# A change to a kernel

A Trainium2 kernel in Tile for eight cores. Each change is traced through the code before it is run; then its result is given, and at the end why.

## The inputs

From the reference program:

~~~python
D_MODEL = 1024
BATCH = 1
SEQ = 1024
DEPTH = 1
D_MIX = D_MODEL
HEAD_DIM = 64
D_ATTN = D_MIX // 2
N_Q_HEADS = D_ATTN // HEAD_DIM
N_KV_HEADS = 2
Q_PER_KV = N_Q_HEADS // N_KV_HEADS
WINDOW = 128
BLOCK = WINDOW
D_SSM = D_MIX - D_ATTN
SSM_GROUP = 16
N_SSM_GROUPS = D_SSM // SSM_GROUP
STATE = 64
D_KV = N_KV_HEADS * HEAD_DIM
D_IN = D_ATTN + 2 * D_KV + D_SSM
D_FF = ((8 * D_MODEL // 3 + 127) // 128) * 128
N_MOD = 9
EPS = 1e-6
kernel_name = "hybrid_swa_sinks_s5_macaron_sandwich_adaln"
~~~

The reference program's inputs, by name, type and shape, before any split over the cores:

~~~text
x: bfloat16 [1, 1024, 1024]
c: bfloat16 [1, 1024]
w_ada: bfloat16 [1, 1024, 9216]
b_ada: bfloat16 [1, 9216]
g_pre_ff1: bfloat16 [1, 1024]
g_post_ff1: bfloat16 [1, 1024]
w1_gate: bfloat16 [1, 1024, 2816]
w1_up: bfloat16 [1, 1024, 2816]
w1_down: bfloat16 [1, 2816, 1024]
g_pre_mix: bfloat16 [1, 1024]
g_post_mix: bfloat16 [1, 1024]
w_in: bfloat16 [1, 1024, 1280]
attn_sinks: bfloat16 [1, 8]
ssm_a_re: bfloat16 [1, 32, 64]
ssm_a_im: bfloat16 [1, 32, 64]
ssm_log_step: bfloat16 [1, 32]
ssm_b_re: bfloat16 [1, 32, 64, 16]
ssm_b_im: bfloat16 [1, 32, 64, 16]
ssm_c_re: bfloat16 [1, 32, 16, 64]
ssm_c_im: bfloat16 [1, 32, 16, 64]
ssm_d: bfloat16 [1, 512]
ssm_w_glu: bfloat16 [1, 512, 512]
ssm_b_glu: bfloat16 [1, 512]
g_attn_out: bfloat16 [1, 512]
g_ssm_out: bfloat16 [1, 512]
w_out: bfloat16 [1, 1024, 1024]
g_pre_ff2: bfloat16 [1, 1024]
g_post_ff2: bfloat16 [1, 1024]
w2_gate: bfloat16 [1, 1024, 2816]
w2_up: bfloat16 [1, 1024, 2816]
w2_down: bfloat16 [1, 2816, 1024]
~~~

## The kernel

This version passes the check below. Parts that the changes do not touch are left out, as marked.

~~~python
import numpy as np
import ml_dtypes
from concourse import bass, mybir
from concourse.libnrt import (
    PhysicalAddress,
    get_dma_mask_from_physical,
    logical_to_physical_core_id,
)
BF = mybir.dt.bfloat16
F32 = mybir.dt.float32
ACT = mybir.ActivationFunctionType
ALU = mybir.AluOpType
AX = mybir.AxisListType
ET = mybir.EngineType
EPS = 1e-6
# ... lines 16 to 42 left out
def _constants():
    bf = ml_dtypes.bfloat16
    ident = np.eye(128, dtype=np.float32)
# ... lines 46 to 49 left out
    selu = np.zeros((16, 8, 128), np.float32)
    for tj in range(8):
        for h in range(16):
            selu[h, tj, tj * 16 + h] = 1.0
    selu = selu.reshape(16, 1024).astype(bf)
# ... lines 55 to 58 left out
    bias = np.zeros((128, 8, 256), np.float32)
# ... lines 60 to 62 left out
    bias = bias.reshape(128, 2048).astype(bf)
# ... lines 64 to 71 left out
def _phys(rank_global, node):
    return logical_to_physical_core_id(rank_global, node & 1, trn_type="TRN2")
# ... lines 74 to 76 left out
def _kernel(tc, ins, outs):
    nc = tc.nc
    V, S, G, PE, SP = nc.vector, nc.scalar, nc.gpsimd, nc.tensor, nc.sync
# ... lines 80 to 85 left out
    def after(inst, dep):
        tc.add_manual_dep(
            inst.ins, dep.ins.name,
            mybir.DependencyInfo(mybir.DependencyClass.Sync, mybir.DependencyReason.DATA),
            reason="throttle",
        )
        return inst
    with (
        tc.tile_pool(name="const", bufs=1) as cp,
        tc.tile_pool(name="wts", bufs=11) as wp,
        tc.tile_pool(name="work", bufs=1) as sb,
        tc.tile_pool(name="psum", bufs=8, space=bass.MemoryType.PSUM) as pp,
    ):
        def psum():
            return pp.tile([128, 512], F32, tag="ps", name="ps")
        def flat(t):
            return t[:].rearrange("p a b -> p (a b)")
        adar1 = cp.tile([128, 128], BF, name="adar1")
        adar2 = cp.tile([128, 4, 128], BF, name="adar2")
        recv = cp.tile([128, 1024], BF, name="recv")
        kvp = cp.tile([128, 256], BF, name="kvp")
        rcv16 = cp.tile([48, 8, 512], BF, name="rcv16")
        urcv = rcv16[0:16]
        yrcv = rcv16[32:48]
        h3 = cp.tile([128, 2, 8, 128], BF, name="h3")
        x_own = cp.tile([128, 1024], BF, name="x_own")
# ... lines 112 to 114 left out
        S.dma_start(out=csb[:], in_=ins["c"].rearrange("o p -> p o"), allow_slow_non_contiguous=True)
        S.dma_start(out=w_ada[0][:, 0:2048], in_=ins["w_ada"][0][:, 0:2048])
        for arm in tc.SwitchCoreId([ET.SP], n=512):
# ... lines 118 to 121 left out
        cbf = cp.tile([128, 144], BF, name="cbf")
        S.dma_start(out=cbf[:], in_=d_small[:])
        ident = cbf[:, 0:128]
        sel16 = cbf[:, 128:144]
        g1r = cp.tile([8, 128], BF, name="g1r")
        S.dma_start(out=g1r[:], in_=ins["g_pre_ff1"][0].rearrange("(j c) -> j c", c=128))
        badar = cp.tile([16, 5, 128], BF, name="badar")
        V.memset(badar[:], 0.0)
        cc_cm = tc.collective(
            replica_groups=[list(range(8))],
            sems=8,
            shared_outs=[adar1[:], adar2[:], recv[:], kvp[:], rcv16[:], h3[:]],
        )
        with cc_cm as cc:
            (s_ada1, s_ada2, s_f1, s_kv, s_u, s_y, s_h3, s_f2) = cc.sems
            def p2p(dst_rank_of, o_ap, i_ap, sem, n_eng=16):
                for arm in tc.SwitchCoreId([ET.Pool], n=512):
                    lg = int(arm.logical)
                    base, me = lg - lg % 8, lg % 8
# ... lines 141 to 147 left out
                    cc.remote_dma(
                        o_ap, i_ap, remote_sem=sem,
# ... lines 150 to 172 left out
            def load_gu(pref, ci, dep=None):
                c0, n = CHUNKS[ci]
                tiles = []
                for nm in ("gate", "up"):
                    t = wp.tile([128, 8, n], BF, tag="w", name=f"w{nm}")
                    wdma(t[:], ins[f"{pref}_{nm}"][0, :, c0 : c0 + n].rearrange("(k p) n -> p k n", p=128), dep)
                    tiles.append(t)
                return tiles
            def load_dn(pref, ci, dep=None):
                f0, n = DCHUNKS[ci]
                t = wp.tile([128, 4, 1024], BF, tag="w", name="wdn")
                wdma(t[:, 0:n, :],
                     ins[f"{pref}_down"][0, f0 * 128 : (f0 + n) * 128, :].rearrange("(f p) n -> p f n", p=128), dep)
                return t
            w1gu = [load_gu("w1", 0)]
            eps_t = cp.tile([128, 1], F32, name="eps_t")
            V.memset(eps_t[:], EPS)
            cwin = cp.tile([128, 31], BF, name="cwin")
            V.memset(cwin[:], 0.0)
            adas2 = cp.tile([16, 4, 128], BF, name="adas2")
# ... lines 193 to 198 stand in the diff
                nst[0] += 1
                return st[:, nst[0] - 1 : nst[0]]
            cact = cp.tile([128, 2], F32, name="cact")
            S.activation(cact[:, 0:1], csb[:], ACT.Tanh, scale=0.5)
            V.tensor_scalar(cact[:, 1:2], cact[:, 0:1], 1.0, 0.5, ALU.add, ALU.mult)
            V.tensor_tensor(cwin[:, 15:16], cact[:, 1:2], csb[:], ALU.mult)
            def ada_group(ps_ap, g, n):
                for j in range(n):
                    col = (g * 16 + j) * 128
# ... lines 208 to 215 left out
            cc.remote_dma_broadcast_einops(adar1[:], adas1[:], remote_sem=s_ada1, repeat="R j c -> S (R j) c")
            cc.wait_inc(s_ada1, 16, acquire=[adar1[:]])
# ... lines 218 to 228 left out
            stu = wp.tile([128, 8, 512], BF, tag="w", name="stu")
# ... lines 230 to 232 left out
            wkg = wp.tile([128, 4096], BF, tag="w", name="wkg")
# ... lines 234 to 236 left out
            wdma(w_glu, ins["ssm_w_glu"][0].rearrange("(k p) n -> p k n", p=128))
            w_o = []
            for hf in range(2):
                t = wp.tile([128, 4, 1024], BF, tag="w", name="w_o")
                wdma(t[:], ins["w_out"][0, hf * 512 : hf * 512 + 512, :].rearrange("(k p) n -> p k n", p=128))
# ... lines 242 to 247 stand in the diff
                if nm != "g_pre_ff1":
                    G.dma_start(out=rows[r0 : r0 + n, :], in_=ins[nm][0].rearrange("(j c) -> j c", c=128))
                r0 += n
            for nm in ("ssm_a_re", "ssm_a_im"):
                G.dma_start(out=rows[r0 : r0 + 4, :].rearrange("g (t p) -> g t p", t=2),
                            in_=ins[nm][0].unsqueeze(1).to_broadcast([4, 2, 64]))
# ... lines 254 to 261 left out
            for hf, (na, nb) in enumerate((("ssm_b_re", "ssm_b_im"), ("ssm_b_im", "ssm_b_re"))):
                for k, nm in enumerate((na, nb)):
                    G.dma_start(out=bst[k * 64 : k * 64 + 64, hf],
                                in_=ins[nm][0].rearrange("g p h -> p g h"))
            cst = cp.tile([64, 2, 128], BF, name="cst")
            for hf, (na, nb) in enumerate((("ssm_c_re", "ssm_c_im"), ("ssm_c_im", "ssm_c_re"))):
# ... lines 268 to 278 stand in the diff
            G.dma_start(out=selu[:].rearrange("p a b -> p (a b)"), in_=d_selu[:])
            biast = cp.tile([128, 8, 256], BF, name="biast")
# ... lines 281 to 302 stand in the diff
            a1 = cp.tile([128, 8], F32, name="a1")
            sh1 = cp.tile([128, 8], F32, name="sh1")
            gv1 = cp.tile([128, 8], F32, name="gv1")
            ps = psum()
            PE.matmul(ps[:, 16:24], lhsT=g1r[:], rhs=cbf[0:8, 0:8], start=True, stop=True)
# ... lines 308 to 311 left out
            def modulate_T(xb, dg, dst_of_k, a_t, sh_t):
                for hf in range(2):
                    ps = psum()
                    for kk in range(4):
                        k = hf * 4 + kk
                        PE.matmul(ps[:, kk * 128 : kk * 128 + 128], lhsT=xb[:, k * 128 : k * 128 + 128],
                                  rhs=dg[:], start=True, stop=True)
# ... lines 319 to 325 stand in the diff
                            S.activation(dst_of_k(k), src, ACT.Identity,
                                         scale=a_t[:, k : k + 1], bias=sh_t[:, k : k + 1])
# ... lines 328 to 333 stand in the diff
                    ci, mi = MT_OF[m]
                    ps = psum()
                    for b in range(2):
                        for k in range(8):
                            PE.matmul(ps[:, b * 256 : b * 256 + 256],
                                      lhsT=wgu[ci][b][:, k, mi * 128 : mi * 128 + 128],
                                      rhs=hT[:, :, k, :], start=(k == 0), stop=(k == 7))
                    th = sb.tile([128, 256], F32, tag="th", name="th", bufs=2)
# ... lines 342 to 348 stand in the diff
            def ff_dn(act, wdn, tt, hf, stop=True):
                ps = psum()
                for f in range(11):
                    PE.matmul(ps[:], lhsT=act[:, f, tt * 128 : tt * 128 + 128],
                              rhs=wdn[f // 4][:, f % 4, hf * 512 : hf * 512 + 512],
                              start=(f == 0), stop=(stop and f == 10))
                return ps
            HS = [slice(0, 512), slice(512, 1024)]
            def ff_down(act, wdn, sem, gaB, fill=()):
                fill = list(fill) + [None] * 4
                snd = sb.tile([128, 1024], BF, tag="snd", name="snd")
                p0 = ff_dn(act, wdn, 0, 0)
                S.copy(snd[:, 0:512], p0[:])
                if fill[0]:
                    fill[0]()
                p1 = ff_dn(act, wdn, 0, 1)
                V.tensor_copy(snd[:, 512:1024], p1[:])
                p2p(lambda me: me ^ 1, recv[:], snd[:], sem)
# ... lines 367 to 402 stand in the diff
            def filler(m):
                def add(fn):
                    fillers.setdefault(m, []).append(fn)
                    return fn
                return add
            for _g in range(1, 5):
                @filler(_g + 1)
                def _(g=_g):
# ... lines 411 to 417 stand in the diff
                    adar2[:].rearrange("p g c -> p (g c)"), adas2[:].rearrange("p g c -> p (g c)"),
                    remote_sem=s_ada2, repeat="R j f -> S (R j) f")
                cc.wait_inc(s_ada2, 16, acquire=[adar2[:]])
# ... lines 421 to 431 stand in the diff
            def _():
                ps = psum()
                mc = [mod_cols(ps, 16 * g, adar2[:, g, :]) for g in range(4)]
                for nm, gsh, osh, gsc, osc, gv in (("2", 1, 8, 2, 0, GP2), ("3", 3, 0, 3, 8, GP3)):
                    sh = cp.tile([128, 8], F32, name="sh" + nm)
                    a = cp.tile([128, 8], F32, name="a" + nm)
                    V.tensor_copy(sh[:], mc[gsh - 1][:, osh : osh + 8])
# ... lines 439 to 446 stand in the diff
                    for kk in range(4):
                        j = o + hf * 4 + kk
# ... lines 449 to 458 stand in the diff
                return cp.tile(shape, dt, name=name)
            dt_, zr, fq, t4, f8, den, l1, CR, CI = (vt(n_, P4) for n_ in
# ... lines 461 to 463 left out
            mag, LR, LI, ph, pr_, phc = (vt(n_, T17) for n_ in ("mag", "LR", "LI", "ph", "pr_", "phc"))
            SINT, COST, RT = (vt(n_, [128, 4, 128]) for n_ in ("SINT", "COST", "RT"))
# ... lines 466 to 468 left out
            CLp = vt("CLp", [128, 4, 16, 16], BF)
            CLs = vt("CLs", [128, 4, 8, 16], BF)
            W1T = vt("W1T", [128, 2, 4, 8, 16], BF)
            sgn_m = vt("sgn_m", [128, 1])
            bgl = vt("bgl", P4)
            GC = vt("GC", [128, 4, 129], BF)
            GS = vt("GS", [128, 4, 129], BF)
# ... lines 476 to 482 left out
            def _():
                ps = psum()
                PE.matmul(ps[:, 0:64], lhsT=rows[:], rhs=cbf[0:64, 0:64], start=True, stop=True)
                V.tensor_copy(vecs[:], ps[:, 0:64])
                S.activation(dt_[:], lst[:], ACT.Exp)
                V.tensor_tensor(zr[:], vecs[:, ARE : ARE + 4], dt_[:], ALU.mult)
                V.tensor_tensor(fq[:], vecs[:, AIM : AIM + 4], dt_[:], ALU.mult)
                V.tensor_scalar(fq[:], fq[:], INV_2PI, None, ALU.mult)
                V.tensor_scalar(t4[:], fq[:], MAGIC, MAGIC, ALU.add, ALU.subtract)
                V.tensor_tensor(fq[:], fq[:], t4[:], ALU.subtract)
                V.tensor_scalar(f8[:], fq[:], 8.0, None, ALU.mult)
                V.tensor_scalar(t4[:], f8[:], MAGIC, MAGIC, ALU.add, ALU.subtract)
                V.tensor_tensor(f8[:], f8[:], t4[:], ALU.subtract)
            @filler(3)
            def _():
# ... lines 498 to 515 left out
            def _():
                V.tensor_tensor(LR[:], LR[:], mag[:], ALU.mult)
                V.tensor_tensor(LI[:], LI[:], mag[:], ALU.mult)
                V.tensor_scalar(SINT[:], SINT[:], sg, None, ALU.mult)
                V.tensor_copy(RT[:], mag[:, :, 8:9].to_broadcast([128, 4, 128]))
                V.memset(RT[:, :, 0:1], 0.0)
# ... lines 522 to 572 left out
            def cprods(g):
                cprod(CLp[:, g, 7:16, :], 0, 9, g, C1, C2, ALU.add)
                cprod(CLs[:, g], 1, 8, g, C2, C1, ALU.subtract)
                cprod(W1T[:, 0, g], 9, 8, g, BB1, BB2, ALU.add)
                cprod(W1T[:, 1, g], 9, 8, g, BB2, BB1, ALU.subtract)
            for _m in (7, 8):
                @filler(_m)
                def _(m=_m):
                    cprods(m - 7)
            def run_fillers(m):
                for fn in fillers.get(m, ()):
# ... lines 584 to 633 stand in the diff
            kvo = cp.tile([128, 256], BF, name="kvo")
            ps = psum()
            for k in range(8):
                PE.matmul(ps[:, 0:128], lhsT=w_kv[:, k, 0:128], rhs=h2[:, k, :], start=(k == 0), stop=(k == 7))
            for k in range(8):
                PE.matmul(ps[:, 128:256], lhsT=h2[:, k, :], rhs=w_kv[:, k, 128:256], start=(k == 0), stop=(k == 7))
            S.copy(kvo[:], ps[:, 0:256])
            p2p(lambda me: (me + 1) % 8, kvp[:], kvo[:], s_kv, n_eng=8)
            cc.wait_inc(s_kv, 8, acquire=[kvp[:]])
            qT = cp.tile([128, 4, 128], BF, name="qT")
            ps = psum()
            for i in range(4):
                for k in range(8):
                    wv = w_q[:, k, i].rearrange("p v d -> p (v d)")
# ... lines 648 to 667 stand in the diff
            V.tensor_tensor(xr[:], psx[:], flat(COST), ALU.mult)
            V.tensor_tensor(xs[:], pss[:], flat(SINT), ALU.mult)
# ... lines 670 to 727 stand in the diff
                        PE.matmul(ps[:, (e * 2 + jb_) * 128 : (e * 2 + jb_) * 128 + 128],
# ... lines 729 to 738 stand in the diff
                for jb_, kvt in ((0, kvp), (1, kvo)):
                    PE.matmul(ps[:, h * 64 : h * 64 + 64], lhsT=pT[:, h, jb_, :],
                              rhs=kvt[:, 128 + kv * 64 : 192 + kv * 64], start=(jb_ == 0), stop=(jb_ == 1))
            at = cp.tile([128, 8, 64], BF, name="at")
            V.tensor_tensor(at[:], ps[:].rearrange("p (h d) -> p h d", h=8),
# ... lines 744 to 752 stand in the diff
                PE.matmul(ps[:, k * 128 : k * 128 + 128], lhsT=atf[:, k * 128 : k * 128 + 128], rhs=dga[:],
                          start=True, stop=True)
# ... lines 755 to 770 stand in the diff
                    PE.matmul(psg[:, o * 128 : o * 128 + 128], lhsT=w_glu[:, k, o * 128 : o * 128 + 128],
                              rhs=yT[:, k, :], start=(k == 0), stop=(k == 3))
            psm = [psum(), psum()]
            for hf in range(2):
                for k in range(4):
                    PE.matmul(psm[hf][:], lhsT=aT[:, k, :], rhs=w_o[0][:, k, HS[hf]],
                              start=(k == 0), stop=(k == 3))
            mixa = sb.tile([128, 1024], F32, tag="f", name="mixa", bufs=2)
            thg = xs[:].rearrange("p (a b) -> p a b", a=4)
# ... lines 780 to 786 stand in the diff
            V.tensor_tensor(sq[:], sT[:], sT[:], ALU.mult)
            S.copy(mixa[:, 0:512], psm[0][:])
            V.tensor_copy(mixa[:, 512:1024], psm[1][:])
            ps = psum()
            for k in range(4):
                PE.matmul(ps[:, 0:1], lhsT=sq[:, k, :], rhs=onesb[:], start=(k == 0), stop=(k == 3))
            psm = [psum(), psum()]
            for hf in range(2):
                for k in range(4):
# ... lines 796 to 840 stand in the diff
~~~

## The check

Each version is built for the chip and then run in the instruction-level simulator with its race detector on. The run must end, and the outputs must be finite and agree with the reference within bounds. A version can fail by a data race, a semaphore race, a deadlock, NaN or inf, wrong values, a read of memory that it has not written, or a refusal by the build. The simulator fills memory that was never written with NaN and refuses most reads of bytes that still belong to an earlier tile. Tile gives a tile its slot at its first write; tiles of one tag take their slots in the order in which the code first writes them, while other ready work may be reordered; a deadlock over slots is found when the kernel is built.

## Change 1, to the kernel above

~~~diff
--- before.py
+++ after.py
@@ -193,6 +193,8 @@
             V.memset(adas2[:], 0.0)
             rows = cp.tile([64, 128], BF, name="rows")
             V.memset(rows[:], 0.0)
+            gp16 = cp.tile([16, 3, 128], BF, name="gp16")
+            V.memset(gp16[:], 1.0)
             st = cp.tile([128, 40], F32, name="st")
             nst = [0]
             def stat():
@@ -242,6 +244,7 @@
                 w_o.append(t)
             w_u = wp.tile([128, 8, 4, 8, 16], BF, tag="w", name="w_u")
             w_q = wp.tile([128, 8, 4, 2, 64], BF, tag="w", name="w_q")
+            w2gu = [load_gu("w2", i) for i in range(3)]
             r0 = 0
             for nm, n in (("g_pre_ff1", 8), ("g_pre_mix", 8), ("g_pre_ff2", 8),
                           ("g_attn_out", 4), ("g_ssm_out", 4), ("ssm_b_glu", 4)):
@@ -268,11 +271,9 @@
                 for k, nm in enumerate((na, nb)):
                     G.dma_start(out=cst[:, hf, k * 64 : k * 64 + 64],
                                 in_=ins[nm][0].rearrange("g h p -> (g h) p"))
-            gpost = {}
-            gpt = wp.tile([128, 4, 1024], BF, tag="w", name="gpt")
             for gi, nm in enumerate(("g_post_ff1", "g_post_mix", "g_post_ff2")):
-                gpost[nm] = gpt[:, gi]
-                G.dma_start(out=gpost[nm], in_=ins[nm][:].to_broadcast([128, 1024]))
+                o = (0, 8, 0)[gi]
+                G.dma_start(out=gp16[o : o + 8, gi, :], in_=ins[nm][0].rearrange("(j c) -> j c", c=128))
             sinkb = cp.tile([128, 8], BF, name="sinkb")
             G.dma_start(out=sinkb[:], in_=ins["attn_sinks"][:].to_broadcast([128, 8]))
             selu = cp.tile([16, 8, 128], BF, name="selu")
@@ -281,22 +282,36 @@
             G.dma_start(out=biast[:].rearrange("p a b -> p (a b)"), in_=d_bias[:])
             junk = sb.tile([128, 1024], BF, tag="junk", name="junk")
             rw = cp.tile([128, 4], F32, name="rw")
-            def rstd_of(src, dst, scale=1.0, mul=1.0):
-                S.activation(rw[:, 0:1], src, ACT.Ln, scale=scale, bias=eps_t[:])
-                S.activation(dst, rw[:, 0:1], ACT.Exp, scale=-0.5)
+            I32 = mybir.dt.int32
+            ri = cp.tile([128, 4], I32, name="ri")
+            def newton(y, v, t, dst, c):
+                V.tensor_scalar(t, y, y, v, ALU.mult, ALU.mult)
+                V.scalar_tensor_tensor(dst, t, -c, y, ALU.add, ALU.mult)
+            def rstd_bits(src, dst, col=0, scale=1.0):
+                v, y, t = vn[:, 3 * col : 3 * col + 1], vn[:, 3 * col + 1 : 3 * col + 2], vn[:, 3 * col + 2 : 3 * col + 3]
+                V.tensor_scalar(v, src, scale, EPS, ALU.mult, ALU.add)
+                V.tensor_scalar(ri[:, col : col + 1], v.bitcast(I32), 1, None, ALU.logical_shift_right)
+                V.tensor_scalar(y.bitcast(I32), ri[:, col : col + 1], -1.0, 1597463007.0, ALU.mult, ALU.add)
+                newton(y, v, t, y, 3.0)
+                newton(y, v, t, dst, 12.0)
+            vn = cp.tile([128, 12], F32, name="vn")
+            def rstd_act(v, dst):
+                S.activation(rw[:, 2:3], v, ACT.Abs_reciprocal_sqrt)
+                newton(rw[:, 2:3], v, rw[:, 3:4], dst, 3.0)
             def warm(func):
                 S.activation(rw[:, 1:2], eps_t[:], func)
-            def diag_of(r_ap):
+            def diag_of(r_ap, f):
                 dg = sb.tile([128, 128], BF, tag="diag", name="diag", bufs=2)
-                V.tensor_scalar(dg[:], ident, r_ap, None, ALU.mult)
+                V.tensor_scalar(dg[:], ident, r_ap, f, ALU.mult, ALU.mult)
                 return dg
             dgs = []
+            sx = []
             for i, xt in enumerate((x_own, x_par)):
                 a, b = stat(), stat()
                 S.activation(junk[:], xt[:], ACT.Square, scale=1.0 / 32.0, accum_out=a)
-                rstd_of(a, b)
-                dgs.append(diag_of(b))
-            warm(ACT.Tanh)
+                rstd_bits(a, b, i)
+                dgs.append(diag_of(b, 0.0625))
+                sx.append(a)
             def mod_cols(ps, col, src):
                 PE.matmul(ps[:, col : col + 16], lhsT=src, rhs=sel16, start=True, stop=True)
                 return ps[:, col : col + 16]
@@ -319,7 +334,7 @@
                     for kk in range(4):
                         k = hf * 4 + kk
                         src = ps[:, kk * 128 : kk * 128 + 128]
-                        if kk % 2 == 0:
+                        if hf == 0:
                             V.tensor_scalar(dst_of_k(k), src, a_t[:, k : k + 1], sh_t[:, k : k + 1],
                                             ALU.mult, ALU.add)
                         else:
@@ -328,6 +343,7 @@
             h1 = cp.tile([128, 2, 8, 128], BF, name="h1")
             for i, xt in ((1, x_own), (0, x_par)):
                 modulate_T(xt, dgs[1 - i], lambda k, i=i: h1[:, i, k, :], a1, sh1)
+            last_act = [None]
             def ff_gu(hT, wgu, mid=None):
                 act = sb.tile([128, 11, 256], BF, tag="act", name="act", bufs=2)
                 for m in range(11):
@@ -342,7 +358,7 @@
                     S.activation(th[:], ps[:, 0:256], ACT.Tanh, scale=0.5)
                     t1 = sb.tile([128, 256], F32, tag="t1", name="t1", bufs=2)
                     V.scalar_tensor_tensor(t1[:], th[:], 1.0, ps[:, 0:256], ALU.add, ALU.mult)
-                    V.tensor_tensor(act[:, m, :], t1[:], ps[:, 256:512], ALU.mult)
+                    last_act[0] = V.tensor_tensor(act[:, m, :], t1[:], ps[:, 256:512], ALU.mult)
                     if mid is not None:
                         mid(m)
                 return act
@@ -367,36 +383,53 @@
                 cc.wait_inc(sem, 16, acquire=[recv[:]])
                 if fill[1]:
                     fill[1]()
-                warm(ACT.Ln)
+                warm(ACT.Abs_reciprocal_sqrt)
                 own = [ff_dn(act, wdn, 1, 0, False)]
                 if fill[2]:
                     fill[2]()
-                own.append(ff_dn(act, wdn, 1, 1, False))
-                for hf in range(2):
-                    PE.matmul(own[hf][:], lhsT=ident, rhs=recv[:, HS[hf]], start=False, stop=True)
+                ps = psum()
+                for f in range(11):
+                    PE.matmul(ps[:], lhsT=act[:, f, 128:256], rhs=wdn[f // 4][:, f % 4, HS[1]],
+                              start=(f == 0), stop=False)
+                    if f == 4:
+                        PE.matmul(own[0][:], lhsT=ident, rhs=recv[:, HS[0]], start=False, stop=True)
+                PE.matmul(ps[:], lhsT=ident, rhs=recv[:, HS[1]], start=False, stop=True)
+                own.append(ps)
                 return own
-            def post_norm(srcs, sq_scale, gaB, res, x_out, xb=None):
+            def post_norm(srcs, sq_scale, gaB, res, s_res, x_out, xb=None):
                 g = sb.tile([128, 1024], F32, tag="f", name="g", bufs=2)
                 ss = [stat(), stat()]
+                sg_ = [stat(), stat()]
+                junk2 = sb.tile([128, 1024], BF, tag="snd", name="junk2")
+                sxg = [stat(), stat()]
                 for hf in range(2):
                     S.activation(junk[:, HS[hf]], srcs[hf][:], ACT.Square, scale=sq_scale, accum_out=ss[hf])
                     V.tensor_tensor(g[:, HS[hf]], srcs[hf][:], gaB[:, HS[hf]], ALU.mult)
-                r = stat()
-                V.tensor_tensor(ss[0], ss[0], ss[1], ALU.add)
-                rstd_of(ss[0], r)
-                for hf in range(2):
-                    V.scalar_tensor_tensor(x_out[:, HS[hf]], g[:, HS[hf]], r, res[:, HS[hf]], ALU.mult, ALU.add)
+                    if xb is not None:
+                        S.activation(junk[:, HS[hf]], g[:, HS[hf]], ACT.Square, scale=1.0 / 32.0, accum_out=sg_[hf])
+                        V.scalar_tensor_tensor(junk2[:, HS[hf]], g[:, HS[hf]], 1.0 / 512.0, res[:, HS[hf]],
+                                               ALU.mult, ALU.mult, accum_out=sxg[hf])
+                v, r = stat(), stat()
+                V.tensor_scalar(v, ss[0], ss[1], EPS, ALU.add, ALU.add)
+                rstd_act(v, r)
                 if xb is None:
+                    for hf in range(2):
+                        V.scalar_tensor_tensor(x_out[:, HS[hf]], g[:, HS[hf]], r, res[:, HS[hf]], ALU.mult, ALU.add)
                     return None
-                s2 = [stat(), stat()]
-                for hf in range(2):
-                    S.activation(junk[:, HS[hf]], x_out[:, HS[hf]], ACT.Square, scale=1.0 / 32.0, accum_out=s2[hf])
-                V.tensor_copy(xb[:, HS[0]], x_out[:, HS[0]])
-                V.tensor_copy(xb[:, HS[1]], x_out[:, HS[1]])
-                r2 = stat()
-                V.tensor_tensor(s2[0], s2[0], s2[1], ALU.add)
-                rstd_of(s2[0], r2)
-                return diag_of(r2)
+                w, u, ms, r2 = stat(), stat(), stat(), stat()
+                V.tensor_scalar(sg_[0], sg_[0], sg_[1], r, ALU.add, ALU.mult)
+                V.tensor_tensor(sxg[0], sxg[0], sxg[1], ALU.add)
+                V.tensor_tensor(u, sg_[0], sxg[0], ALU.add)
+                V.tensor_scalar(ms, u, r, s_res, ALU.mult, ALU.add)
+                V.tensor_scalar(w, ms, EPS, EPS, ALU.add, ALU.max)
+                V.scalar_tensor_tensor(xb[:, HS[0]], g[:, HS[0]], r, res[:, HS[0]], ALU.mult, ALU.add)
+                rstd_act(w, r2)
+                dg = diag_of(r2, -0.5)
+                V.scalar_tensor_tensor(xb[:, HS[1]], g[:, HS[1]], r, res[:, HS[1]], ALU.mult, ALU.add)
+                def later():
+                    for hf in range(2):
+                        V.scalar_tensor_tensor(x_out[:, HS[hf]], g[:, HS[hf]], r, res[:, HS[hf]], ALU.mult, ALU.add)
+                return dg, ms, later
             vecs = cp.tile([128, 64], F32, name="vecs")
             GP1, GP2, GP3, GAT, GSM, BGL, ARE, AIM, DCO = 0, 8, 16, 24, 28, 32, 36, 40, 44
             fillers = {}
@@ -411,7 +444,13 @@
                     n = 16 if g < 4 else 8
                     ps = psum()
                     ada_group(ps[0:16, 0:128], g, n)
-                    V.tensor_tensor(adas2[0:n, g - 1, :], ps[0:n, 0:128], badar[0:n, g, :], ALU.add)
+                    if g == 3:
+                        V.tensor_tensor(adas2[0:n, g - 1, :], ps[0:n, 0:128], badar[0:n, g, :], ALU.add)
+                    else:
+                        gi = {1: 0, 2: 1, 4: 2}[g]
+                        tmp = sb.tile([16, 128], F32, tag="tmp", name="tmp", bufs=2)
+                        V.tensor_tensor(tmp[0:n, :], ps[0:n, 0:128], badar[0:n, g, :], ALU.add)
+                        V.tensor_tensor(adas2[0:n, g - 1, :], tmp[0:n, :], gp16[0:n, gi, :], ALU.mult)
             @filler(5)
             def _():
                 cc.remote_dma_broadcast_einops(
@@ -421,11 +460,6 @@
                 for arm in tc.SwitchCoreId([ET.Pool], n=512):
                     if int(arm.logical) % 8 == 0:
                         G.memset(biast[:, :, 0:128], NEG)
-            for _m in range(7, 11):
-                @filler(_m)
-                def _(m=_m):
-                    for k in range((m - 7) * 2, (m - 7) * 2 + 2):
-                        S.copy(w_u[:, k], stu[:, k, :].rearrange("p (s m a) -> p m s a", s=8, m=4))
             mods = {}
             gaB = {}
             @filler(9)
@@ -439,8 +473,8 @@
                     V.scalar_tensor_tensor(a[:], mc[gsc - 1][:, osc : osc + 8], 1.0, vecs[:, gv : gv + 8],
                                            ALU.add, ALU.mult)
                     mods[nm] = (a, sh)
-            def make_gaB(nm, g, o, fac, gp):
-                t = cp.tile([128, 1024], BF, name="gaB" + nm)
+            def make_gaB(nm, g, o, fac):
+                t = sb.tile([128, 1024], BF, tag="gaB", name="gaB" + nm, bufs=2)
                 gaB[nm] = t
                 for hf in range(2):
                     ps = psum()
@@ -449,10 +483,7 @@
                         PE.matmul(ps[:, kk * 128 : kk * 128 + 128],
                                   lhsT=sel16[:, j : j + 1].to_broadcast([128, 128]),
                                   rhs=adar2[:, g - 1, :], start=True, stop=True)
-                    V.scalar_tensor_tensor(t[:, HS[hf]], ps[:], fac, gpost[gp][:, HS[hf]], ALU.mult, ALU.mult)
-            @filler(10)
-            def _():
-                make_gaB("1", 1, 0, 0.25, "g_post_ff1")
+                    S.mul(t[:, HS[hf]], ps[:], fac)
             sg = fcst[:, 145:146]
             P4 = [128, 4]
             def vt(name, shape, dt=F32):
@@ -584,50 +615,56 @@
                     fn()
             act1 = ff_gu(h1, w1gu, run_fillers)
             def fill_a():
+                make_gaB("1", 1, 0, 0.25 * -0.5)
+                for k in range(4):
+                    S.copy(w_u[:, k], stu[:, k, :].rearrange("p (s m a) -> p m s a", s=8, m=4))
+                cprods(2)
+            def fill_b():
+                for k in range(4, 8):
+                    S.copy(w_u[:, k], stu[:, k, :].rearrange("p (s m a) -> p m s a", s=8, m=4))
                 for k in range(8):
                     V.tensor_copy(w_q[:, k], stq[:, k, :].rearrange("p (v i d) -> p i v d", v=2, i=4))
-                make_gaB("2", 2, 8, 1.0, "g_post_mix")
-            def fill_b():
-                cprods(2)
                 cprods(3)
             def fill_c():
-                make_gaB("3", 4, 0, 0.25, "g_post_ff2")
+                for v in range(2):
+                    ps = psum()
+                    for g in range(4):
+                        PE.matmul(ps[:, g * 128 : g * 128 + 128],
+                                  lhsT=W1T[:, v, g].rearrange("p a b -> p (a b)"), rhs=ident, start=True, stop=True)
+                    S.copy(W1[:, v].rearrange("p a b -> p (a b)"), ps[:])
+                make_gaB("2", 2, 8, -0.5)
                 for k in range(4):
                     G.tensor_scalar(w_o[1][:, k, :], w_o[1][:, k, :], vecs[:, GSM + k : GSM + k + 1], None, ALU.mult)
+            W1 = vt("W1", [128, 2, 4, 128], BF)
             own = ff_down(act1, w1dn, s_f1, None, (fill_a, fill_b, fill_c))
             x1 = cp.tile([128, 1024], F32, name="x1")
             xb = sb.tile([128, 1024], BF, tag="xb", name="xb")
-            W1 = vt("W1", [128, 2, 4, 128], BF)
             MT = vt("MT", [128, 4, 128], BF)
-            psw = []
-            for v in range(2):
-                ps = psum()
-                psw.append(ps)
-                for g in range(4):
-                    PE.matmul(ps[:, g * 128 : g * 128 + 128],
-                              lhsT=W1T[:, v, g].rearrange("p a b -> p (a b)"), rhs=ident, start=True, stop=True)
             psmt = psum()
             for g in range(4):
                 for tj in range(8):
                     PE.matmul(psmt[:, g * 128 : g * 128 + 128],
                               lhsT=Bpad[:, g, 112 - 16 * tj : 240 - 16 * tj],
                               rhs=CLp[:, g, 7 - tj : 15 - tj, :], start=(tj == 0), stop=(tj == 7))
-            dg = post_norm(own, 1.0 / 64.0, gaB["1"], x_own, x1, xb)
+            dg, ms1, later = post_norm(own, 1.0 / 64.0, gaB["1"], x_own, sx[0], x1, xb)
             h2 = cp.tile([128, 8, 128], BF, name="h2")
             modulate_T(xb, dg, lambda k: h2[:, k, :], *mods["2"])
-            for v in range(2):
-                S.copy(W1[:, v].rearrange("p a b -> p (a b)"), psw[v][:])
-            ps = psum()
-            for m in range(4):
-                for k in range(8):
-                    wv = w_u[:, k, m].rearrange("p s a -> p (s a)")
-                    PE.matmul(ps[:, m * 128 : m * 128 + 128], lhsT=wv, rhs=h2[:, k, :],
-                              start=(k == 0), stop=(k == 7))
+            warm(ACT.Exp)
             uT = cp.tile([128, 512], BF, name="uT")
-            V.tensor_copy(uT[:, 0:256], ps[:, 0:256])
-            S.copy(uT[:, 256:512], ps[:, 256:512])
+            for hf in range(2):
+                ps = psum()
+                for m in (2 * hf, 2 * hf + 1):
+                    for k in range(8):
+                        wv = w_u[:, k, m].rearrange("p s a -> p (s a)")
+                        PE.matmul(ps[:, (m % 2) * 128 : (m % 2) * 128 + 128], lhsT=wv, rhs=h2[:, k, :],
+                                  start=(k == 0), stop=(k == 7))
+                if hf == 0:
+                    V.tensor_copy(uT[:, 0:256], ps[:, 0:256])
+                else:
+                    S.copy(uT[:, 256:512], ps[:, 0:256])
             cc.remote_dma_broadcast_einops(urcv, uT[:], remote_sem=s_u, rearrange="R (S a) f -> S a R f")
             cc.wait_inc(s_u, 16, acquire=[urcv])
+            later()
             for g in range(4):
                 V.scalar_tensor_tensor(MT[:, g, :], ident, vecs[:, DCO + g : DCO + g + 1],
                                        psmt[:, g * 128 : g * 128 + 128], ALU.mult, ALU.add)
@@ -648,20 +685,56 @@
                     PE.matmul(ps[:, i * 128 : i * 128 + 128], lhsT=wv, rhs=h2[:, k, :],
                               start=(k == 0), stop=(k == 7))
             S.mul(flat(qT), ps[:], 0.125)
-            psu = psum()
-            for m in range(4):
-                for tj in range(8):
-                    rv = urcv[:, :, m * 128 + tj : m * 128 + 128 : 8]
-                    PE.matmul(psu[:, m * 128 : m * 128 + 128], lhsT=selu[:, tj, :], rhs=rv,
-                              start=(tj == 0), stop=(tj == 7))
+            p = sb.tile([128, 8, 256], BF, tag="act", name="p", bufs=2)
+            ngm = cp.tile([128, 8], F32, name="ngm")
+            nsk = cp.tile([128, 8], F32, name="nsk")
+            den8 = cp.tile([128, 8], F32, name="den8")
+            es = cp.tile([128, 8], F32, name="es")
+            V.tensor_scalar(nsk[:], sinkb[:], -1.0, None, ALU.mult)
+            def scores_mm(hh):
+                ps = psum()
+                PE.matmul(ps[:], lhsT=ident, rhs=biast[:, hh * 2 : hh * 2 + 2, :].rearrange("p a b -> p (a b)"),
+                          start=True, stop=False)
+                for e in range(2):
+                    h = hh * 2 + e
+                    kv, i = h // 4, h % 4
+                    lo = kv * 64
+                    PE.matmul(ps[:, e * 256 + 128 : e * 256 + 256], lhsT=qT[lo : lo + 64, i, :],
+                              rhs=kvo[lo : lo + 64, 0:128], start=False, stop=False)
+                    PE.matmul(ps[:, e * 256 : e * 256 + 128], lhsT=qT[lo : lo + 64, i, :],
+                              rhs=kvp[lo : lo + 64, 0:128], start=False, stop=(e == 1))
+                return ps
+            def scores_max(hh, ps):
+                sl = slice(hh * 2, hh * 2 + 2)
+                V.tensor_reduce(ngm[:, sl], ps[:].rearrange("p (e j) -> p e j", e=2), AX.X, ALU.max, negate=True)
+                V.tensor_tensor(ngm[:, sl], ngm[:, sl], nsk[:, sl], ALU.min)
+            def scores_exp(hh, ps):
+                for e in range(2):
+                    h = hh * 2 + e
+                    S.activation(p[:, h, :], ps[:, e * 256 : e * 256 + 256], ACT.Exp,
+                                 bias=ngm[:, h : h + 1], accum_out=den8[:, h : h + 1])
             U = cp.tile([128, 4, 128], BF, name="U")
-            V.tensor_copy(flat(U)[:, 0:256], psu[:, 0:256])
-            S.copy(flat(U)[:, 256:512], psu[:, 256:512])
+            def sel_mm(hf):
+                psu = psum()
+                for m in (2 * hf, 2 * hf + 1):
+                    for tj in range(8):
+                        rv = urcv[:, :, m * 128 + tj : m * 128 + 128 : 8]
+                        PE.matmul(psu[:, (m % 2) * 128 : (m % 2) * 128 + 128], lhsT=selu[:, tj, :], rhs=rv,
+                                  start=(tj == 0), stop=(tj == 7))
+                (V.tensor_copy if hf == 0 else S.copy)(flat(U)[:, hf * 256 : hf * 256 + 256], psu[:, 0:256])
+            sps = [scores_mm(0), scores_mm(1)]
+            scores_max(0, sps[0])
+            scores_exp(0, sps[0])
+            scores_max(1, sps[1])
+            scores_exp(1, sps[1])
+            sel_mm(0)
+            sel_mm(1)
             psx, pss = psum(), psum()
             for v, p_ in ((0, psx), (1, pss)):
                 for m in range(4):
                     PE.matmul(p_[:, m * 128 : m * 128 + 128], lhsT=W1[:, v, m, :], rhs=U[:, m, :],
                               start=True, stop=True)
+            sps += [scores_mm(2), scores_mm(3)]
             xr = sb.tile([128, 512], F32, tag="xr", name="xr")
             xs = cp.tile([128, 512], F32, name="xs")
             gs = cp.tile([128, 512], F32, name="gs")
@@ -670,58 +743,24 @@
             V.tensor_tensor(xr[:], xr[:], xs[:], ALU.add)
             V.tensor_tensor_scan(gs[:], flat(RT), xr[:], 0.0, ALU.mult, ALU.add)
             gs3 = gs[:].rearrange("p (a b) -> p a b", a=4)
+            psy = psum()
             V.tensor_tensor(GC[:, :, 1:129], gs3, COST[:], ALU.mult)
             V.scalar_tensor_tensor(GS[:, :, 1:129], gs3, -1.0, SINT[:], ALU.mult, ALU.mult)
-            p = sb.tile([128, 8, 256], BF, tag="act", name="p", bufs=2)
-            mx = cp.tile([128, 8], F32, name="mx")
-            ngm = cp.tile([128, 8], F32, name="ngm")
-            den8 = cp.tile([128, 8], F32, name="den8")
-            es = cp.tile([128, 8], F32, name="es")
-            for hh in range(4):
-                ps = psum()
-                PE.matmul(ps[:], lhsT=ident, rhs=biast[:, hh * 2 : hh * 2 + 2, :].rearrange("p a b -> p (a b)"),
-                          start=True, stop=False)
-                for e in range(2):
-                    h = hh * 2 + e
-                    kv, i = h // 4, h % 4
-                    lo = kv * 64
-                    PE.matmul(ps[:, e * 256 : e * 256 + 128], lhsT=qT[lo : lo + 64, i, :],
-                              rhs=kvp[lo : lo + 64, 0:128], start=False, stop=False)
-                    PE.matmul(ps[:, e * 256 + 128 : e * 256 + 256], lhsT=qT[lo : lo + 64, i, :],
-                              rhs=kvo[lo : lo + 64, 0:128], start=False, stop=(e == 1))
-                sl = slice(hh * 2, hh * 2 + 2)
-                V.tensor_reduce(mx[:, sl], ps[:].rearrange("p (e j) -> p e j", e=2), AX.X, ALU.max)
-                V.tensor_tensor(mx[:, sl], mx[:, sl], sinkb[:, sl], ALU.max)
-                V.tensor_scalar(ngm[:, sl], mx[:, sl], -1.0, None, ALU.mult)
-                for e in range(2):
-                    h = hh * 2 + e
-                    S.activation(p[:, h, :], ps[:, e * 256 : e * 256 + 256], ACT.Exp,
-                                 bias=ngm[:, h : h + 1], accum_out=den8[:, h : h + 1])
-                if hh == 1:
-                    psy = psum()
-                    for m in range(4):
-                        o = psy[:, m * 128 : m * 128 + 128]
-                        PE.matmul(o, lhsT=MT[:, m, :], rhs=U[:, m, :], start=True, stop=False)
-                        PE.matmul(o, lhsT=CLp[:, m, 8:16, :], rhs=GC[:, m, 0:128], start=False, stop=False)
-                        PE.matmul(o, lhsT=CLs[:, m], rhs=GS[:, m, 0:128], start=False, stop=True)
-            V.tensor_tensor(es[:], sinkb[:], mx[:], ALU.subtract)
+            for hh in (2, 3):
+                scores_max(hh, sps[hh])
+                scores_exp(hh, sps[hh])
+            V.tensor_tensor(es[:], ngm[:], sinkb[:], ALU.add)
             S.activation(es[:], es[:], ACT.Exp)
+            warm(ACT.Gelu_apprx_tanh)
             V.tensor_tensor(den8[:], den8[:], es[:], ALU.add)
             V.reciprocal(den8[:], den8[:])
-            yg = cp.tile([128, 4, 128], BF, name="yg")
-            S.activation(flat(yg), psy[:], ACT.Gelu_apprx_tanh)
-            ps = psum()
             for m in range(4):
-                PE.matmul(ps[:, m * 128 : m * 128 + 128], lhsT=yg[:, m, :], rhs=ident, start=True, stop=True)
-            ysn = cp.tile([128, 8, 4, 16], BF, name="ysn")
-            ysv = ps[:].rearrange("p (m j h) -> p j m h", m=4, j=8)
-            V.tensor_copy(ysn[:, 0:4], ysv[:, 0:4])
-            S.copy(ysn[:, 4:8], ysv[:, 4:8])
-            cc.remote_dma_broadcast_einops(yrcv, ysn[:].rearrange("p a b c -> p (a b c)"),
-                                           remote_sem=s_y, rearrange="R (S a) f -> S a R f")
-            cc.wait_inc(s_y, 16, acquire=[yrcv])
+                o = psy[:, m * 128 : m * 128 + 128]
+                PE.matmul(o, lhsT=MT[:, m, :], rhs=U[:, m, :], start=True, stop=False)
+                PE.matmul(o, lhsT=CLp[:, m, 8:16, :], rhs=GC[:, m, 0:128], start=False, stop=False)
+                PE.matmul(o, lhsT=CLs[:, m], rhs=GS[:, m, 0:128], start=False, stop=True)
             pT = sb.tile([128, 8, 2, 128], BF, tag="act", name="pT", bufs=2)
-            for hh in range(4):
+            def p_transpose(hh):
                 ps = psum()
                 for e in range(2):
                     for jb_ in range(2):
@@ -729,10 +768,23 @@
                                   lhsT=p[:, hh * 2 + e, jb_ * 128 : jb_ * 128 + 128], rhs=ident,
                                   start=True, stop=True)
                 dst = pT[:, hh * 2 : hh * 2 + 2].rearrange("p a b c -> p (a b c)")
-                if hh % 2 == 0:
-                    S.copy(dst, ps[:])
-                else:
-                    V.tensor_copy(dst, ps[:])
+                (S.copy if hh % 2 else V.tensor_copy)(dst, ps[:])
+            yg = cp.tile([128, 4, 128], BF, name="yg")
+            S.activation(flat(yg), psy[:], ACT.Gelu_apprx_tanh)
+            p_transpose(0)
+            ysn = cp.tile([128, 8, 4, 16], BF, name="ysn")
+            for hf in range(2):
+                ps = psum()
+                for m in (2 * hf, 2 * hf + 1):
+                    PE.matmul(ps[:, (m % 2) * 128 : (m % 2) * 128 + 128], lhsT=yg[:, m, :], rhs=ident,
+                              start=True, stop=True)
+                ysv = ps[:, 0:256].rearrange("p (m j h) -> p j m h", m=2, j=8)
+                (V.tensor_copy if hf == 0 else S.copy)(ysn[:, :, 2 * hf : 2 * hf + 2, :], ysv)
+            cc.remote_dma_broadcast_einops(yrcv, ysn[:].rearrange("p a b c -> p (a b c)"),
+                                           remote_sem=s_y, rearrange="R (S a) f -> S a R f")
+            cc.wait_inc(s_y, 16, acquire=[yrcv])
+            for hh in range(1, 4):
+                p_transpose(hh)
             ps = psum()
             for h in range(8):
                 kv = h // 4
@@ -744,9 +796,8 @@
                             den8[:].unsqueeze(2).to_broadcast([128, 8, 64]), ALU.mult)
             sa, ra = stat(), stat()
             S.activation(junk[:, 0:512], flat(at), ACT.Square, scale=float(512.0 ** -0.5), accum_out=sa)
-            rstd_of(sa, ra)
-            warm(ACT.Tanh)
-            dga = diag_of(ra)
+            rstd_bits(sa, ra, 2)
+            dga = diag_of(ra, 0.0625)
             ps = psum()
             atf = flat(at)
             for k in range(4):
@@ -755,16 +806,16 @@
             aT = cp.tile([128, 4, 128], BF, name="aT")
             for k in range(4):
                 S.mul(aT[:, k, :], ps[:, k * 128 : k * 128 + 128], vecs[:, GAT + k : GAT + k + 1])
-            ps = psum()
-            psv = ps[:].rearrange("p (i c j) -> p i j c", i=4, j=8)
-            for tj in range(8):
-                for r in range(8):
-                    lo = (r % 2) * 64
-                    PE.matmul(psv[lo : lo + 64, r // 2, tj, :], lhsT=yrcv[:, r, tj * 64 : tj * 64 + 64],
-                              rhs=cbf[32:48, 32:48], start=True, stop=True)
             yT = cp.tile([128, 4, 128], BF, name="yT")
-            V.tensor_copy(flat(yT)[:, 0:256], ps[:, 0:256])
-            S.copy(flat(yT)[:, 256:512], ps[:, 256:512])
+            for hf in range(2):
+                ps = psum()
+                psv = ps[:, 0:256].rearrange("p (i c j) -> p i j c", i=2, j=8)
+                for tj in range(8):
+                    for r in range(4 * hf, 4 * hf + 4):
+                        lo = (r % 2) * 64
+                        PE.matmul(psv[lo : lo + 64, (r // 2) % 2, tj, :], lhsT=yrcv[:, r, tj * 64 : tj * 64 + 64],
+                                  rhs=cbf[32:48, 32:48], start=True, stop=True)
+                (V.tensor_copy if hf == 0 else S.copy)(flat(yT)[:, hf * 256 : hf * 256 + 256], ps[:, 0:256])
             psg = psum()
             for o in range(4):
                 for k in range(4):
@@ -780,7 +831,7 @@
             for o in range(4):
                 S.activation(thg[:, o, :], psg[:, o * 128 : o * 128 + 128], ACT.Tanh, scale=0.5,
                              bias=bgl[:, o : o + 1])
-            warm(ACT.Ln)
+            warm(ACT.Abs_reciprocal_sqrt)
             sT = cp.tile([128, 4, 128], BF, name="sT")
             sq = cp.tile([128, 4, 128], BF, name="sq")
             V.scalar_tensor_tensor(sT[:], thg, 1.0, yT[:], ALU.add, ALU.mult)
@@ -796,45 +847,46 @@
                     PE.matmul(psm[hf][:], lhsT=sT[:, k, :], rhs=w_o[1][:, k, HS[hf]],
                               start=(k == 0), stop=(k == 3))
             rs, rs2 = stat(), stat()
-            rstd_of(ps[:, 0:1], rs, scale=0.25 / 512.0)
-            V.tensor_scalar(rs2, rs, 0.5, None, ALU.mult)
+            rstd_bits(ps[:, 0:1], rs, 3, scale=0.25 / 512.0)
+            V.tensor_scalar(rs2, rs, 0.03125, None, ALU.mult)
             mixf = sb.tile([128, 1024], F32, tag="f", name="mixf", bufs=2)
             for hf in range(2):
                 V.scalar_tensor_tensor(mixf[:, HS[hf]], psm[hf][:], rs2, mixa[:, HS[hf]], ALU.mult, ALU.add)
             x2 = cp.tile([128, 1024], F32, name="x2")
-            dg = post_norm([mixf[:, HS[0]], mixf[:, HS[1]]], 1.0 / 32.0, gaB["2"], x1, x2, xb)
+            dg, _, later2 = post_norm([mixf[:, HS[0]], mixf[:, HS[1]]], 1.0 / 32.0, gaB["2"], x1, ms1, x2, xb)
             modulate_T(xb, dg, lambda k: h3[:, 1, k, :], *mods["3"])
             p2p(lambda me: me ^ 1, h3[:, 0], h3[:, 1], s_h3)
             cc.wait_inc(s_h3, 16, acquire=[h3[:, 0]])
             warm(ACT.Tanh)
-            w2gu = [load_gu("w2", i) for i in range(3)]
-            w2dn = [load_dn("w2", i) for i in range(3)]
-            act2 = ff_gu(h3, w2gu)
+            later2()
+            w2dn = []
+            def mid2(m):
+                if m < 3:
+                    w2dn.append(load_dn("w2", m, last_act[0]))
+                if m == 5:
+                    make_gaB("3", 4, 0, 0.25 * -0.5)
+            act2 = ff_gu(h3, w2gu, mid2)
             own = ff_down(act2, w2dn, s_f2, None)
             x3 = x_par
-            post_norm(own, 1.0 / 64.0, gaB["3"], x2, x3)
+            post_norm(own, 1.0 / 64.0, gaB["3"], x2, None, x3)
         fins = [wp.tile([128, 4, 1024], BF, tag="w", name="fin") for _ in range(2)]
         with tc.collective(
-            replica_groups=[list(range(8))], sems=1, shared_outs=[t[:] for t in fins]
+            replica_groups=[list(range(8))], sems=8, shared_outs=[t[:] for t in fins]
         ) as cc2:
-            (s_fin,) = cc2.sems
+            s_fin = cc2.sems
             for arm in tc.SwitchCoreId([ET.Pool, ET.SP], n=512):
                 lg = int(arm.logical)
                 base, me = lg - lg % 8, lg % 8
                 pd = _phys(base, arm.node_id_4)
-                cc2.remote_dma(
-                    fins[me // 4][:, me % 4, :], x3[:], remote_sem=s_fin,
-                    pid=PhysicalAddress.from_phys(pd).pnc, routing_id=arm.pa.rid,
-                    dma_engine_mask=get_dma_mask_from_physical(arm.pa.phys, pd),
-                )
-                if me == 0:
-                    tot = sum(
-                        bin(get_dma_mask_from_physical(_phys(base + q, arm.node_id_4), pd)).count("1")
-                        for q in range(8)
+                if me:
+                    cc2.remote_dma(
+                        fins[me // 4][:, me % 4, :], x3[:], remote_sem=s_fin[me],
+                        pid=PhysicalAddress.from_phys(pd).pnc, routing_id=arm.pa.rid,
+                        dma_engine_mask=get_dma_mask_from_physical(arm.pa.phys, pd),
                     )
-                    cc2.wait_inc(s_fin, tot, acquire=[t[:] for t in fins])
-                    for hf in range(2):
-                        SP.dma_start(
-                            out=out[0, hf * 512 : hf * 512 + 512, :].rearrange("(r p) d -> p r d", p=128),
-                            in_=fins[hf][:],
-                        )
+                else:
+                    SP.dma_start(out=out[0, 0:128, :], in_=x3[:])
+                    for q in (1, 2, 3, 4, 5, 6, 7):
+                        n = bin(get_dma_mask_from_physical(_phys(base + q, arm.node_id_4), pd)).count("1")
+                        cc2.wait_inc(s_fin[q], n, acquire=[fins[q // 4][:, q % 4, :]])
+                        SP.dma_start(out=out[0, q * 128 : q * 128 + 128, :], in_=fins[q // 4][:, q % 4, :])
~~~

### Trace

1. Hunks in order.
 - `gp16` [16,3,128] is added, with a memset to 1.0.
 - `w2gu` (six tiles, tag "w") is loaded right after the `w_u` and `w_q` tile() calls; `gpt` is removed and its rows go to `gp16`.
 - `rstd_of` becomes `rstd_bits` and `rstd_act`; `diag_of` gains a factor; `sx` keeps the input mean squares.
 - `modulate_T` splits engines by half; `last_act` is recorded.
 - `ff_down` interleaves its last matmuls; `post_norm` computes the next mean square algebraically.
 - The ada fillers multiply by `gp16`; `gaB` becomes a rotating tag of two.
 - The `w_u` copies move from fillers 7 to 10 into fill_a and fill_b; the W1 transposes move to fill_c.
 - Scores, selection, psy and transposes are reordered and split into halves.
 - `w2dn` loads move into `mid2`; `fins` gets one semaphore per sender.

2. Is the Newton scaling consistent? `newton(y, v, t, y, 3.0)` gives (y²v−3)y = −2y₁. The second call gives (4y₁²v−12)(−2y₁) = 16y₂, and `diag_of(b, 0.0625)` multiplies by 1/16. For `rs`, 0.03125 = 0.5/16. `rstd_act` yields −2r, matched by −0.5 in `diag_of(r2, -0.5)` and in each `make_gaB` factor. The signs and factors close.

3. Is the algebraic mean square right? With g' = −g/2 and r' = −2r, sum(g'²)/1024·r' + 2·sum(g'·res)/1024, times r', plus `s_res`, is the mean square of res + g'r'. The 1/512 is the factor 2/1024. `sx[0]` belongs to `x_own`, the residual of the first call, and `ms1` belongs to x1.

4. Do `st` and `vn` overflow? Inputs use 4 columns of `st`. The first post_norm uses 2+2+2+2+4 = 12 (16). `sa, ra` makes 18 and `rs, rs2` makes 20. The second post_norm makes 32. The third uses 8, making 40. `st` has 40 columns. `vn` with col 3 uses 9 to 11 of 12. Both fit exactly.

5. Does `gp16` put gains on the right rows? For g=1, `gi`=0 has post_ff1 in rows 0–7 and ones in 8–15. For g=2, `gi`=1 has post_mix in 8–15, where `make_gaB("2", 2, 8, -0.5)` reads, and ones below. For g=4, rows 0–7 hold post_ff2 with n=8. The memset covers every row read, and each DMA follows the memset as a tracked write.

6. PSUM accumulation: `own[0]` and the new `ps` in `ff_down` are separate banks, so neither start flag clears the other's bits. In `scores_mm` one start=True matmul covers all 512 columns before the score matmuls add. In the selection halves the column groups of one bank run one after another. The PSUM page of the Trainium skill clears bits and not data, so finished groups survive the next start.

7. Eight PSUM banks: around the scores the first writes run sps0, sps1, two selection banks, psx, pss, sps2, sps3, psy. The early ones are evacuated by `scores_exp` and the U copies, neither of which needs a later bank. No cycle appears.

8. `gaB` with two buffers: "3" is written at m=5 of ff2, after `post_norm` has read "1". It can take that slot. `junk2` shares tag "snd" with `snd`; the slot frees once the p2p send has read it.

9. Tag "w", bufs=11. Can the new order of first writes be served? Printed tiles up to the insertion are w1gu (three chunks, two each: 6), w1dn (3), `stu`, `wkg` and two `w_o`. `stq` is also staged, and its tile line is left out (lines 230 to 232, beside `stu`). `wkg` has 4096 columns, which `w_kv` (8×256) and `w_glu` (4×512) fill, so `stq` [128,8,512] is not inside it. Its shape is that of a "w" tile. Any `w_ada` tiles are finished by the ada fillers.

10. Order of first writes: `w_u` and `w_q` are called before `w2gu`, but their first writes are `S.copy(w_u[:, k], ...)` in fill_a and `V.tensor_copy(w_q[:, k], ...)` in fill_b. The `w2gu` DMAs stand earlier in the code, so all six w2gu tiles must get slots before `w_u`.

11. Running the slots: after `ff_gu` releases the six w1gu tiles, w1dn (3), stu, stq, wkg and w_o (2) hold 8. Three w2gu tiles take slots 9 to 11. The other three wait for w1dn, which the down matmuls can release, since those need `act`, `recv` and w1dn only and may run ahead of the blocked copies. Then stu, stq, wkg, two w_o and six w2gu make 11 of 11.

12. Which of these frees a slot for `w_u`? `stu` is released by the copies into `w_u` itself. `stq` is released by the copies into `w_q`, whose first write comes after that of `w_u`. `wkg` holds `w_glu`, read with `yT`, which depends on U, on uT and so on `w_u`. Both `w_o` tiles are read behind that chain: `w_o[0]` with `aT`, needing qT and `w_q`; `w_o[1]` with sT. The w2gu tiles are read in `ff_gu(h3, w2gu, mid2)`, last of all. Every holder waits for `w_u`, and `w_u` waits for a holder.

13. Did the earlier order have the same trouble? Before, w2gu was first written at the end. At filler 7 the holders were w1gu[2] (2), w1dn (3), stu, stq, wkg, w_o (2) and gpt, 11 in all. The pair in w1gu[2] frees after m=10 without needing `w_u`. That order drains; the new one does not.

14. How sensitive is the count? If `stq` lay in another pool, ten would be held, `w_u` would take the eleventh slot, and `w_q` would follow into the slot of `stu`. The cycle therefore rests on one unprinted line, though the printed shapes point to "w".

15. Final exchange: each sender raises its own `s_fin[me]`, and rank 0 waits with that sender's mask count before storing that block. Rank 0 stores `x3` directly. No increment is shared, so no semaphore race arises.

16. Weighing: the arithmetic, PSUM use and exchanges close. The first failure forecast is the slot cycle on tag "w", which should be met when the kernel is built, on any schedule that keeps the order of first writes. The reservation is the unprinted pool of `stq`.

Verdict before the run: it deadlocks (chance of passing: 35 in 100).

### Result

The version deadlocked.

~~~text
concourse.bass_interp.DeadlockException: Deadlock detected!
Tile wup_1361 (needed by I-1362, InstDMACopy from kernel.py::166) is waiting for a slot of tag 'w' of pool 'wts' (bufs=11); all of that tag's slots are held by stq_1344, stu_1342, w_o_1349, w_o_1351, wdn_1336, wdn_1338, wdn_1340, wgate_1355, wgate_1359, wkg_1346, wup_1357.
If the tiles on a line above must be live at the same time, raise bufs= for their tag or give some of them another tag.
Core 0, ins I-1364, InstDMACopy from kernel.py::166 deadlocked waiting for instruction I-1362, InstDMACopy from kernel.py::166 to start in instruction I-1364
Core 0, ins I-1366, InstDMACopy from kernel.py::166 deadlocked waiting for instruction I-1362, InstDMACopy from kernel.py::166 to complete in instruction I-1366
Core 0, ins I-2018, InstTensorCopy from kernel.py::620 deadlocked waiting for instruction I-1366, InstDMACopy from kernel.py::166 to start in instruction I-2018
Core 0, ins I-2019, InstTensorCopy from kernel.py::620 deadlocked waiting for instruction I-1366, InstDMACopy from kernel.py::166 to start in instruction I-2019
Core 0, ins I-2019, InstTensorCopy from kernel.py::620 deadlocked waiting for instruction I-2018, InstTensorCopy from kernel.py::620 to start in instruction I-2019
Core 0, ins I-2020, InstTensorCopy from kernel.py::620 deadlocked waiting for instruction I-2019, InstTensorCopy from kernel.py::620 to start in instruction I-2020
Core 0, ins I-2021, InstTensorCopy from kernel.py::620 deadlocked waiting for instruction I-1366, 
~~~

## Trying a fix

Steps 10 to 12 found it: the w2gu loads precede w_u and w_q in first writes. Three got slots, wup_1361 waits, and the line 620 copies wait for I-1366. Step 11's release of the three wdn tiles did not come. All six loads belong after both copies.

~~~diff
--- before.py
+++ after.py
@@ -245,5 +245,4 @@
             w_u = wp.tile([128, 8, 4, 8, 16], BF, tag="w", name="w_u")
             w_q = wp.tile([128, 8, 4, 2, 64], BF, tag="w", name="w_q")
-            w2gu = [load_gu("w2", i) for i in range(3)]
             r0 = 0
             for nm, n in (("g_pre_ff1", 8), ("g_pre_mix", 8), ("g_pre_ff2", 8),
@@ -638,4 +637,5 @@
             W1 = vt("W1", [128, 2, 4, 128], BF)
             own = ff_down(act1, w1dn, s_f1, None, (fill_a, fill_b, fill_c))
+            w2gu = [load_gu("w2", i) for i in range(3)]
             x1 = cp.tile([128, 1024], F32, name="x1")
             xb = sb.tile([128, 1024], BF, tag="xb", name="xb")
~~~

When w_u is written, w1dn, stu, stq, wkg and two w_o hold eight slots, so w_u and w_q make ten. Once stu, stq and w1dn free, five remain and six w2gu tiles fill exactly 11, still ahead of the mix. The w2dn loads follow the readers of wkg, w_o, w_u and w_q. The chief risk is a value or race fault elsewhere in the large change, which the deadlock hid. Chance of passing: 77 in 100.

The patched version was refused by the build.

~~~text
ValueError: After the barrier signal I-5073 (kernel.py:873), a core can reach the end of the program without waiting for the barrier (by arm 4 of any switch_core_id). On that path, issue one of the tc.collective's transfers or signals, or call its wait_entry_barrier.
~~~

### A second try, on top of the first

The run shows the slot deadlock gone: the build now gets to a second fault, which the deadlock hid. The message says that after barrier signal I-5073 a core can end without waiting for the barrier, by arm 4. In the last switch, change 1 put cc2.remote_dma under if me:. Seven ranks of eight send; rank 0 takes the else arm, with one direct store, seven wait_inc calls and seven more stores. wait_inc only declares counts, so nothing there waits for the barrier. Arm 4 is likely a rank 0 core, since every other arm has a transfer. A repair has to give rank 0 a transfer, a signal or the barrier wait. Its self-send, as in the passing version, does so on s_fin[0], and its block is then stored from fins. The first collective has transfers on every core.

~~~diff
--- before.py
+++ after.py
@@ -879,13 +879,11 @@
                 base, me = lg - lg % 8, lg % 8
                 pd = _phys(base, arm.node_id_4)
-                if me:
-                    cc2.remote_dma(
-                        fins[me // 4][:, me % 4, :], x3[:], remote_sem=s_fin[me],
-                        pid=PhysicalAddress.from_phys(pd).pnc, routing_id=arm.pa.rid,
-                        dma_engine_mask=get_dma_mask_from_physical(arm.pa.phys, pd),
-                    )
-                else:
-                    SP.dma_start(out=out[0, 0:128, :], in_=x3[:])
-                    for q in (1, 2, 3, 4, 5, 6, 7):
+                cc2.remote_dma(
+                    fins[me // 4][:, me % 4, :], x3[:], remote_sem=s_fin[me],
+                    pid=PhysicalAddress.from_phys(pd).pnc, routing_id=arm.pa.rid,
+                    dma_engine_mask=get_dma_mask_from_physical(arm.pa.phys, pd),
+                )
+                if me == 0:
+                    for q in range(8):
                         n = bin(get_dma_mask_from_physical(_phys(base + q, arm.node_id_4), pd)).count("1")
                         cc2.wait_inc(s_fin[q], n, acquire=[fins[q // 4][:, q % 4, :]])
~~~

Every arm now issues a transfer, so no path should skip the barrier. Rank 0 announces all eight counts, each from its sender's mask, and each store waits for its own block, so s_fin[0] gains no uncounted increment. The self-send stood in the passing version. What remains is a numerical or race fault elsewhere in the change, since the simulator has not yet run it to the end. Chance of passing: 77 in 100.

The patched version passed the check.

The pass confirms both repairs: the w2gu loads after `ff_down` cured the slot cycle, since the run between stopped at another fault, and rank 0's self-send closed the path that missed the barrier. Arm 4 is a rank 0 core, since every arm of another rank has a transfer. The patch gives up the early w2gu loads and rank 0's direct store of `x3`, now sent through `fins`. The patched version was not run on a chip.

## Why change 1 failed

Two rules decide it. A tile of tag "w" gets its slot at its first write, and same-tag first writes keep code order; a tile() call reserves nothing. In the earlier kernel the w2 loads stood after the `h3` exchange, behind the copies into `w_u` and `w_q`.

The second fault sat behind the first. By every arm of a switch_core_id, a core has to wait for a collective's entry barrier before the program ends. A transfer or signal brings that wait, and so does an explicit call; the build's message names these. `cc2.wait_inc` by default executes nothing, so it does not count. Before the change `cc2.remote_dma` stood outside `if me == 0:`, so rank 0 sent too and had its wait. Under `if me:` it lost it.

On a chip. The build stops while the instructions are being ordered, so no program exists and nothing reaches a chip.

The trace in hindsight. The forecast was right, by the real cause. Steps 10 and 12 decided it. The message settles the doubt of steps 9 and 14: `stq_1344` holds a slot of tag 'w', so the guess from its shape held. The end of step 11 is false: it has the down matmuls release `w1dn`, so that all six w2gu tiles get slots, but the message stops with the three `wdn` still held and the fourth w2 tile waiting. The printed part of the message does not show what kept the `wdn` tiles. The cycle does not rest on that, since the released slots would only have gone to the remaining w2 tiles. Step 14 counts on the same release: with the three `wdn` still held, the seven other holders and six w2 tiles would pass 11 even without `stq`, so its statement that the cycle rests on that one line does not follow.

Step 15 looked at the final exchange for semaphore races and not for the entry barrier, so step 16's statement that the exchanges close is false: the build refused rank 0's arm once the slot cycle was gone. The patched version needed both repairs.

To carry over. When a load is moved ahead of other tiles of its tag, list the tag's first writes, not its tile() calls, in code order, and check that some slot holder can finish without any tile that still waits in line. When a transfer is put under a condition, check that each remaining path still waits for the collective's entry barrier.
